# A change to a kernel

A Trainium2 kernel in raw Bass. Each change is traced through the code before it is run; then its result is given, and at the end why.

## The inputs

From the reference program:

~~~python
D_MODEL = 1024
BATCH = 1
SEQ = 512
DEPTH = 2
DEC_BATCH = 8
DEC_SEQ = 4
PAST_LEN = 256
PAGE_SIZE = 128
N_MIXERS = 2
CONV_EXPAND = 2
D_CONV = CONV_EXPAND * D_MODEL
CONV_WIDTH = 31
CONV_STATE = CONV_WIDTH - 1
N_HEADS = 16
HEAD_DIM = D_MODEL // N_HEADS
N_KV_GROUPS = 4
HEADS_PER_GROUP = N_HEADS // N_KV_GROUPS
D_ATTN = N_HEADS * HEAD_DIM
D_KV = N_KV_GROUPS * HEAD_DIM
CMP_BLOCK = 32
CMP_STRIDE = 16
CMP_HIDDEN = 2 * HEAD_DIM
SEL_BLOCK = 64
N_SELECT = 16
WINDOW = 512
N_BRANCH = 3
N_KV_SLOTS = 6
N_PAGED_SLOTS = 4
Q_BLOCK = 64
NSA_IN = 2 * D_ATTN + N_KV_SLOTS * D_KV + N_BRANCH * N_HEADS
N_CONV_LAYERS = (DEPTH + 1) // 2
N_NSA_LAYERS = DEPTH // 2
NORM_EPS = 1e-6
FORCE_SCORE = 1e4
kernel_name = "conformer_conv_nsa_hybrid_step"
_drawn_inputs = setup_inputs
def setup_inputs(seed: int = 0) -> dict:
    key = jax.random.key(seed)
    ks = jax.random.split(key, 24)
    nrm = lambda k, shape, sc: jax.random.normal(k, shape, jnp.float32) * sc
    n_pages = PAST_LEN // PAGE_SIZE
    n_used = DEC_BATCH * n_pages
    n_pool = (5 * n_used + 3) // 4
    perm = jax.random.permutation(ks[0], n_pool)
    page_table = perm[:n_used].reshape(DEC_BATCH, n_pages).astype(jnp.int32)
    win_keep = min(WINDOW, PAST_LEN)
    return {
        "x_prompt": nrm(ks[1], (BATCH, SEQ, D_MODEL), 1.0),
        "x_sample": nrm(ks[2], (DEC_BATCH, DEC_SEQ, D_MODEL), 1.0),
        "cache_kv": nrm(ks[3], (N_NSA_LAYERS, n_pool, PAGE_SIZE, N_PAGED_SLOTS, N_KV_GROUPS, HEAD_DIM), 1.0),
        "state_kv_win": nrm(ks[4], (N_NSA_LAYERS, DEC_BATCH, win_keep, 2, N_KV_GROUPS, HEAD_DIM), 1.0),
        "state_conv": nrm(ks[5], (N_CONV_LAYERS, DEC_BATCH, CONV_STATE, D_CONV), 0.5),
        "page_table": page_table,
        "norm_g": 1.0 + nrm(ks[6], (DEPTH, D_MODEL), 0.02),
        "final_norm_g": 1.0 + nrm(ks[7], (D_MODEL,), 0.02),
        "conv_w_in": nrm(ks[8], (N_CONV_LAYERS, D_MODEL, 3 * D_CONV), D_MODEL ** -0.5),
        "conv_dw_w": nrm(ks[9], (N_CONV_LAYERS, CONV_WIDTH, D_CONV), CONV_WIDTH ** -0.5),
        "conv_dw_b": nrm(ks[10], (N_CONV_LAYERS, D_CONV), 0.02),
        "conv_ln_g": 1.0 + nrm(ks[11], (N_CONV_LAYERS, D_CONV), 0.02),
        "conv_ln_b": nrm(ks[12], (N_CONV_LAYERS, D_CONV), 0.02),
        "conv_w_out": nrm(ks[13], (N_CONV_LAYERS, D_CONV, D_MODEL), D_CONV ** -0.5),
        "nsa_w_in": nrm(ks[14], (N_NSA_LAYERS, D_MODEL, NSA_IN), D_MODEL ** -0.5),
        "nsa_w_out": nrm(ks[15], (N_NSA_LAYERS, D_ATTN, D_MODEL), D_ATTN ** -0.5),
        "nsa_cmp_pe": nrm(ks[16], (N_NSA_LAYERS, 2, CMP_BLOCK, HEAD_DIM), 0.1),
        "nsa_cmp_w1": nrm(ks[17], (N_NSA_LAYERS, 2, CMP_BLOCK, HEAD_DIM, CMP_HIDDEN), (CMP_BLOCK * HEAD_DIM) ** -0.5),
        "nsa_cmp_w2": nrm(ks[18], (N_NSA_LAYERS, 2, CMP_HIDDEN, HEAD_DIM), CMP_HIDDEN ** -0.5),
    }
def setup_inputs(seed=0):
    import zlib
    import numpy as np
    out = dict(_drawn_inputs(seed))
    spreads = {}
    factors = {'final_norm_g': 2.865,
     'conv_dw_b': 3.995,
     'conv_ln_g': 7.023,
     'conv_ln_b': 8.0,
     'nsa_cmp_pe': 3.658}
    for name, (base, spread) in spreads.items():
        noise = np.random.default_rng([zlib.crc32(name.encode()), seed]).standard_normal(out[name].shape)
        drawn = base * np.exp(spread * noise) if base else spread * noise
        out[name] = jnp.asarray(drawn.astype(out[name].dtype))
    for name, factor in factors.items():
        out[name] = (out[name] * factor).astype(out[name].dtype)
    return out
~~~

## The kernel

This version passes the check below. Parts that the changes do not touch are left out, as marked.

~~~python
import numpy as np
import concourse.bass as bass
from concourse import mybir
from contextlib import ExitStack
F32 = mybir.dt.float32
F32R = mybir.dt.float32r
I32 = mybir.dt.int32
ACT = mybir.ActivationFunctionType
ALU = mybir.AluOpType
AX = mybir.AxisListType
P = 128
D = 1024
KT = D // P
NP_, NS_ = 512, 32
T = NP_ + NS_
TA = 256
TB = T - TA
Q = T // 4
SEQS, STEPS = 8, 4
DC = 2048
CT = DC // P
TAPS = 31
STATE = TAPS - 1
PTAPS = 4
PTAPS_LAST = 24
NSH = 4
NCG = 4
GW = NP_ + PTAPS_LAST - NSH
BTAPS = 6
MTAPS = 3
ATAPS = TAPS - PTAPS - BTAPS - MTAPS
ASTEPS = ATAPS - 1
BSTEPS = BTAPS + 2
# ... lines 34 to 40 left out
CSUB = CSTRIDE // 2
# ... lines 42 to 46 left out
VTOK = 2 * GROUPS * HD + GL
VH = VTOK // 2
FT_KV, FT_Q, FT_Z = 8, 8, 8
FT = FT_KV + FT_Q + FT_Z
NKEY = PAST + NS_
# ... lines 52 to 57 stand in the diff
def unit(u):
    m = u // 4
    return u % 4 // 2, m // 2, 2 * (m % 2) + u % 2
def slope_of(i, r):
# ... lines 62 to 65 left out
def build(nc, io):
    ctx = ExitStack()
    with ctx:
        def at(name, shape, offset, dt=F32):
            return nc.alloc_sbuf_tensor_at(name, shape, dt, offset=offset)
        def sem(name):
            return ctx.enter_context(nc.semaphore(name))
        ROW = T * 4
        o = BASE
        X = at("X", [P, KT, T], o); o += KT * ROW
        SM = o; o += 12288
        HR = o; o += KT * ROW
        W1R = o; o += 16384
        G0 = o; o += 2 * KT * ROW
        G1 = o
        NR = 229344 - 4 * ROW
# ... lines 82 to 84 left out
        gains = at("gains", [P, 3, KT], s); s += 96
        lng = at("lng", [P, CT], s); s += 64
        lnb = at("lnb", [P, CT], s); s += 64
        SMT = s
        taps = at("taps", [P, CT, 32], s); s += CT * 128
# ... lines 90 to 97 stand in the diff
        ringAh = at("ringAh", [P, 3, KT, P], W1R, F32R)
        diag = at("diag", [P, 2, PTAPS // NSH, NCG, 32], W1R + 3 * KT * P * 4)
        diag_last = at("diag_last", [P, PTAPS_LAST // NSH, NCG, 32], W1R)
        C = at("C", [P, CT, T], G0)
        s = G1
        Z1 = at("Z1", [P, CT, T], s); s += CT * ROW
        ringA = at("ringA", [P, 2, 3, KT, P], s); RINGA = s
        ringAl = at("ringAl", [P, 2, 3, KT, P], s, F32R)
        s += 2 * 3 * KT * P * 4
        VS = at("VS", [P, CT, SEQS, STATE + STEPS], s); s += CT * SEQS * (STATE + STEPS) * 4
        VP = at("VP", [P, 2, STATE + NP_], s); s += 2 * 2176
        sig = at("sig", [P, 2, T], s); s += 2 * ROW
        acc = at("acc", [P, NP_], s); s += NP_ * 4
# ... lines 111 to 117 stand in the diff
        Ch = at("Ch", [P, CT, T], G1, F32R)
        Cl = at("Cl", [P, CT, T], G0, F32R)
# ... lines 120 to 126 stand in the diff
        s += 2 * NP_ * 4
        rowsel = at("rowsel", [NS_, 2, P], s)
        vcs = at("vcs", [P, GROUPS * HD], s); s += GROUPS * HD * 4
        assert s <= VSR + 17408
        s = VSR + 17408
# ... lines 132 to 137 left out
        KKm = at("KKm", [P, 2, CSUB, GROUPS * 32 + 2], NR)
        cmpm = at("cmpm", [P, CSUB, SEQS * GROUPS, 16], G0)
        S = at("S", [P, 4, NP_], s); s += 4 * NP_ * 4
        assert s <= NR - 2048
        cache_cmp = at("cache_cmp", [P, 2, SEQS * GROUPS, P], G1)
        cache_sel = at("cache_sel", [P, SEQS, NPG, 4 * P], G1)
        s = RINGA - 2048
        KTm = at("KTm", [P, 2, 2, T], s); s += 4 * ROW
# ... lines 146 to 170 left out
        PTA = at("PTA", [P, 2, 2, 2, 2, P], HR)
        PTB = at("PTB", [P, 2, 4, 2, P], HR + 8 * 2 * P * 4)
# ... lines 173 to 207 left out
        ps = ctx.enter_context(nc.psum_tensor("ps", [P, 8, 512], F32))
        def halves(i):
            return ((ps[:, 2 * i, 0:TA], slice(0, TA)), (ps[:, 2 * i + 1, 0:TB], slice(TA, T)))
        def prompt_of(i):
            return ps[:, 2 * i:2 * i + 2, 0:TA]
        def windows(ap, n):
            return bass.AP(ap.tensor, ap.offset, [list(ap.ap[0]), [1, NSH], [1, n]])
        def sample_of(i):
            return ps[:, 2 * i + 1, TA:TB]
# ... lines 217 to 222 left out
        g_in = sem("g_in")
        wA_in = [sem(f"wA_in{i}") for i in range(2)]
        wC_in = [sem(f"wC_in{i}") for i in range(3)]
# ... lines 226 to 228 left out
        squared = sem("squared")
        sq_summed = sem("sq_summed")
# ... lines 231 to 238 left out
        x_again = sem("x_again")
        wAh_ready = sem("wAh_ready")
        wAl_ready = sem("wAl_ready")
        diag_ready = sem("diag_ready")
        taps_done = sem("taps_done")
        ones_set = sem("ones_set")
        gate_done = sem("gate_done")
        lin_done = sem("lin_done")
        z_done = sem("z_done")
        sig_ready = sem("sig_ready")
        z_kept = sem("z_kept")
        tail_kept = sem("tail_kept")
        tap_set = sem("tap_set")
        v_ready = sem("v_ready")
        near_set = sem("near_set")
        near_step = sem("near_step")
        mid_set = sem("mid_set")
        mid_sum = sem("mid_sum")
        kept_step = sem("kept_step")
        pool_step = sem("pool_step")
# ... lines 259 to 266 left out
        wCh_ready = sem("wCh_ready")
# ... lines 268 to 373 left out
        def _(sp):
# ... lines 375 to 383 left out
            sp.dma_start(taps[:], io["taps"]).then_inc(wrep_in, 16)
            for j in range(NCG):
                src = io["taps"][32 * j:32 * j + 32]
                n = CT * 32 - NSH + 1
                sp.dma_start(wrep[:, j].rearrange("p t k -> p (t k)")[:, 0:n], windows(src, n)).then_inc(wrep_in, 16)
            src = io["ident"][0:32, 0:32]
            sp.dma_start(istack[:], bass.AP(src.tensor, src.offset, [list(src.ap[0]), [0, NSH], [1, 32]])).then_inc(wrep_in, 16)
# ... lines 391 to 395 left out
            def spread_taps(c, par, ptaps=PTAPS, strips=range(NCG)):
                sp.wait_ge(v_ready, 2 * c + 1)
                if reaches(c, 1):
                    sp.wait_ge(taps_done, c)
                k0, width = TAPS - ptaps, NP_ + ptaps - NSH
                for j in strips:
                    src = VP[32 * j:32 * j + 32, par, k0:k0 + width]
                    sp.dma_start(G[:, j, 0:width], windows(src, width)).then_inc(g_in, 16)
# ... lines 404 to 408 left out
                spread_taps(2 * j, 0)
                load_wA(2 * j + 2, 0, j)
                spread_taps(2 * j + 1, 1)
                load_wA(2 * j + 3, 1, j)
# ... lines 413 to 429 stand in the diff
            sp.wait_ge(pool_step, 7 * CT)
            for n in range(3):
                sp.dma_start(ringE[:, n], io["w_f"][n]).then_inc(wE_in[n], 16)
            sp.dma_start(wtok[:], io["w_t"]).then_inc(wtok_in, 16)
            sp.wait_ge(out1_done, KT)
            sp.wait_ge(pages_in, 16)
            def load_cache_cmp(i):
                page = sp.value_load(pages[0:1, i:i + 1], min_val=0, max_val=io["cache_cmp"].shape[0] - 1)
                q, pg = divmod(i, NPG)
                for kv in range(2):
                    sp.dma_start(cache_cmp[:, kv, q::SEQS, pg * SEL:(pg + 1) * SEL],
                                 io["cache_cmp"][bass.ds(page, 1), :, kv].rearrange("o p g t -> (o p) g t")).then_inc(cmp_in, 16)
            for n in range(3, FT):
# ... lines 443 to 449 left out
                if n == FT_KV + 3:
# ... lines 451 to 456 left out
                    sp.dma_start(io["v_new"][0:NS_, 4], V[0:NS_, 4, 0:2 * GROUPS * HD]).then_inc(stored, 16)
# ... lines 458 to 487 left out
        def _(pe):
            def add_up(bank, row, first, last, n=Q):
                for j in range(4):
                    mm = nc.tensor.matmul(ps[32 * j:32 * j + 32, bank, 0:n], ones[:, 0:32], row[:, n * j:n * j + n],
                                          start=first, stop=last)
                return mm
# ... lines 494 to 499 left out
            for k in range(KT):
                pe.wait_ge(squared, k + 1)
                add_up(7, sq[:, k % 2], k == 0, k == KT - 1).then_inc(sq_summed, 1)
            pe.wait_ge(rstd_kept, 1)
            for half in range(2):
                for b in range(2):
                    j = 2 * b + half
                    mm = nc.tensor.matmul(ps[:, 6 + b, Q * half:Q * half + Q], ones[32 * j:32 * j + 1, :],
                                          rstd4[32 * j:32 * j + 1, :], start=True, stop=True)
# ... lines 509 to 513 left out
            def split_product(dst_of, wh, wl, xh, xl, first, last):
                for w, x, begins, ends in ((wh, xh, first, False), (wh, xl, False, False), (wl, xh, False, last)):
                    for dst, cols in dst_of:
                        mm = nc.tensor.matmul(dst, w, x[:, cols], start=begins, stop=ends)
                return mm
            def project(c, par, j, pair, done):
                pe.wait_ge(wAl_ready, 3 * c + j + 1)
                for k in range(KT):
                    mm = split_product(halves(pair), ringAh[:, j, k, :], ringAl[:, par, j, k, :],
                                       Hh[:, k, :], Xl[:, k, :], k == 0, k == KT - 1)
                mm.then_inc(done, 1)
            def add_to_mean(c):
# ... lines 526 to 539 stand in the diff
                if reaches(c, 1):
                    pe.wait_ge(sig_ready, c)
                project(c, par, 0, 0, gate_done)
                if reaches(c, 1):
                    add_taps(c - 1, [diag[:, 1 - par, q] for q in range(PTAPS // NSH)])
                    pe.wait_ge(v_ready, 2 * c)
                project(c, par, 1, 1, lin_done)
                if reaches(c, 1):
                    pe.wait_ge(z_kept, c)
                project(c, par, 2, 2, z_done)
            def first_tile():
                for k in range(KT):
                    pe.wait_ge(h1h_ready, k + 1)
                    pe.wait_ge(h1l_ready, k + 1)
                    for j in range(2):
                        if k == 0:
                            pe.wait_ge(wAl_ready, j + 1)
                        mm = split_product(halves(j), ringAh[:, j, k, :], ringAl[:, 0, j, k, :],
                                           Hh[:, k, :], Xl[:, k, :], k == 0, k == KT - 1)
# ... lines 559 to 581 stand in the diff
                return split_product(halves(1 + (n + 1) % 3), ringCh[n % 3][:, k, :], ringCl[:, n % 3, k, :],
                                     Ch[:, k, :], Cl[:, k, :], k == 0, k == CT - 1)
            def sum_x(k):
                pe.wait_ge(squared, KT + CT + k + 1)
                add_up(0, sq[:, k % 2], k == 0, k == KT - 1).then_inc(sq_summed, 1)
            pe.wait_ge(wCh_ready, 2)
# ... lines 588 to 595 left out
            for n in range(2, KT):
                pe.wait_ge(wCh_ready, n + 1)
# ... lines 598 to 675 left out
            for kv in range(2):
# ... lines 677 to 679 left out
                for m in range(CSUB):
                    pe.wait_ge(cmpm_ready, CSUB * kv + m + 1)
                    for a in range(2):
                        w, first, last = W1[:, kv, CSUB * a + m, :], m == a == 0, m == CSUB - 1 and a == 1
# ... lines 684 to 779 left out
            def pv(i, m, half):
                gp, b, late = i // 4, m // 2, m % 2
                bank = 6 + i % 2
# ... lines 783 to 791 left out
                for k in range(2 * half, 2 * half + 2):
                    first = max(k, 2 * late)
                    for j in range(4):
                        v = b * GROUPS * HD + gp * P + 32 * j
                        src = (PTB[:, j // 2, k] if late else PTA[:, b, j // 2, k])[:, first % 2:2, :]
# ... lines 797 to 942 left out
            spread(2, rstd4).then_inc(rstd_ready, 1)
        @block.scalar
        def _(act):
            for k in range(KT):
                act.wait_ge(x_in[k // 2], 16)
                if k >= 2:
                    act.wait_ge(sq_summed, k - 1)
                nc.scalar.activation(sq[:, k % 2, :], X[:, k, :], ACT.Square).then_inc(squared, 1)
            act.wait_ge(ones_set, 3)
            def root(n, cols=Q):
                nc.scalar.activation(scrap[:, 0:1], one[:], ACT.Sqrt)
                act.wait_ge(inv_var, n)
                nc.scalar.activation(rstd4[:, 0:cols], rstd4[:, 0:cols], ACT.Sqrt).then_inc(rstd_kept, 1)
            root(1)
            def high_wA(par, j):
                nc.scalar.activation(ringAh[:, j], ringA[:, par, j], ACT.Copy).then_inc(wAh_ready, 1)
            act.wait_ge(wA_in[0], 16)
            for j in range(3):
                high_wA(0, j)
            for k in range(KT):
# ... lines 963 to 968 stand in the diff
                    act.wait_ge(v_ready, 2 * c - 2)
                nc.scalar.activation(sig[:, par, 0:NP_].rearrange("p (b t) -> p b t", b=2), prompt_of(0), ACT.Sigmoid)
                nc.scalar.activation(sig[:, par, NP_:T], sample_of(0), ACT.Sigmoid).then_inc(sig_ready, 1)
                if next_turn is not None:
                    act.wait_ge(wA_in[1 - par], 16 * next_turn)
                    high_wA(1 - par, 0)
# ... lines 975 to 980 stand in the diff
                    for j in range(2, NCG):
# ... lines 982 to 992 stand in the diff
                        act.wait_ge(kept_step, BSTEPS * (c - 1) + 2)
                    for j in range(MTAPS):
                        tap = ATAPS + j
# ... lines 996 to 1005 stand in the diff
            with act.Fori(1, CT // 2 - 1) as j:
                tile(2 * j, 0, j + 1)
# ... lines 1008 to 1019 stand in the diff
                    act.wait_ge(sq_summed, KT + c - 3)
                nc.scalar.activation(sqc[:, c % 4, :], C[:, c, :], ACT.Square).then_inc(squared, 1)
            root(2)
            nc.scalar.activation(scrap[:, 1:2], one[:], ACT.Silu)
            def high_wC(n):
                if n == 3:
                    act.wait_ge(wCl_first, 3)
                if n >= 3:
                    act.wait_ge(out1_done, n - 2)
# ... lines 1029 to 1034 stand in the diff
                                         bias=lnb[:, c:c + 1]).then_inc(activated, 1)
                if c >= 2:
                    act.wait_ge(c_gated, c - 1)
                    nc.scalar.activation(Ch[:, c - 2, :], C[:, c - 2, :], ACT.Copy).then_inc(ch_ready, 1)
            def square_x(k):
                act.wait_ge(x_added, k + 1)
                act.wait_ge(sq_summed, KT + CT + k - 1)
                nc.scalar.activation(sq[:, k % 2, :], X[:, k, :], ACT.Square).then_inc(squared, 1)
            def high_wE(n):
# ... lines 1044 to 1048 left out
                nc.scalar.activation(ringEh[n % 2][:], ringE[:, n % 3], ACT.Copy).then_inc(wEh_ready, 1)
# ... lines 1050 to 1055 left out
            def high_h(k):
                nc.scalar.activation(Hh[:, k, :], X[:, k, :], ACT.Copy, scale=gains[:, 1, k:k + 1]).then_inc(hh_ready, 1)
# ... lines 1058 to 1077 left out
            for i in range(5):
                rows = slice(0, P) if i < 4 else slice(P - NS_, P)
                act.wait_ge(tok_done, i + 1)
                nc.scalar.activation(V[0:rows.stop - rows.start, i, :].rearrange("p (b n) -> p b n", b=2),
                                     ps[rows, tok_bank(i):tok_bank(i) + 2, 0:VH], ACT.Copy,
                                     scale=rcol[rows, i:i + 1]).then_inc(v_kept, 1)
# ... lines 1084 to 1171 left out
        def _(dve):
            nc.vector.memset(ones[:], 1.0).then_inc(ones_set, 1)
            nc.vector.memset(VP[:, :, 0:STATE], 0.0).then_inc(ones_set, 1)
            nc.vector.memset(one[:], 1.0).then_inc(ones_set, 1)
            def inverse_variance(n, bank, count, done, cols=Q):
                dve.wait_ge(sq_summed, done)
                nc.vector.tensor_scalar(rstd4[:, 0:cols], ps[:, bank, 0:cols], 1.0 / count, EPS,
                                        ALU.mult, ALU.add).then_inc(mean_sq, 1)
                dve.wait_ge(mean_sq, n)
                nc.vector.reciprocal(rstd4[:, 0:cols], rstd4[:, 0:cols]).then_inc(inv_var, 1)
            def normalized(dst, src, gain, factor):
                return nc.vector.scalar_tensor_tensor(quarters(dst), quarters(src), gain, factor, ALU.mult, ALU.mult)
            def low_h1(k):
                dve.wait_ge(h1h_ready, k + 1)
                nc.vector.tensor_tensor(Xl[:, k, :], X[:, k, :], Hh[:, k, :].bitcast(F32), ALU.subtract).then_inc(h1l_ready, 1)
# ... lines 1187 to 1189 left out
            for k in range(KT):
                x2 = X[:, k, :].rearrange("p (b t) -> p b t", b=2)
                nc.vector.scalar_tensor_tensor(x2, x2, gains[:, 0, k:k + 1], ps[:, 6:8, 0:2 * Q],
                                               ALU.mult, ALU.mult).then_inc(h_ready, 1)
                if k >= 1:
                    low_h1(k - 1)
            low_h1(KT - 1)
# ... lines 1197 to 1203 stand in the diff
                    dve.wait_ge(near_step, ASTEPS * c + k - 1)
                nc.vector.scalar_tensor_tensor(acc[:] if k == last else ps[:, 7], src, w, ps[:, 7],
                                               ALU.mult, ALU.add).then_inc(near_step, 1)
            def far_tap(c, par, j):
                k = ATAPS + MTAPS + j
                dst = C[:, c, 0:NP_] if j == BTAPS - 1 else ps[:, 6]
# ... lines 1210 to 1219 stand in the diff
                    dve.wait_ge(tail_kept, c - 1)
                nc.vector.tensor_tensor(VP[:, par, STATE:].rearrange("p (b t) -> p b t", b=2), prompt_of(1),
                                        sig[:, par, 0:NP_].rearrange("p (b t) -> p b t", b=2),
                                        ALU.mult).then_inc(v_ready, 1)
# ... lines 1224 to 1252 stand in the diff
            dve.wait_ge(pool_step, 7 * CT)
# ... lines 1254 to 1259 stand in the diff
            def scale(c):
                nc.vector.tensor_tensor(quarters(C[:, c, :]), quarters(C[:, c, :]), ps[:, 0:4, 0:Q],
                                        ALU.mult).then_inc(scaled, 1)
            for c in range(CT + 4):
                if c < CT:
                    scale(c)
                if c >= 4:
                    dve.wait_ge(ch_ready, c - 3)
                    nc.vector.tensor_tensor(Cl[:, c - 4, :], C[:, c - 4, :], Ch[:, c - 4, :].bitcast(F32),
                                            ALU.subtract).then_inc(cl_ready, 1)
            def low_wC(n):
                dve.wait_ge(wCh_ready, n + 1)
                nc.vector.tensor_tensor(ringCl[:, n % 3], ringC[:, n % 3], ringCh[n % 3][:].bitcast(F32),
                                        ALU.subtract).then_inc(wCl_ready, 1)
            for n in range(KT):
                if n + 3 < KT:
                    low_wC(n + 3)
                if n == 0:
                    dve.wait_ge(x_again, 16)
                dve.wait_ge(out1_done, n + 1)
                nc.vector.tensor_tensor(X[:, n, 0:NP_].rearrange("p (b t) -> p b t", b=2), prompt_of(1 + (n + 1) % 3),
                                        X[:, n, 0:NP_].rearrange("p (b t) -> p b t", b=2), ALU.add)
                nc.vector.tensor_tensor(X[:, n, NP_:T], sample_of(1 + (n + 1) % 3), X[:, n, NP_:T],
                                        ALU.add).then_inc(x_added, 1)
            dve.wait_ge(x_added, KT)
            def low_wE(n):
# ... lines 1286 to 1288 left out
                nc.vector.tensor_tensor(ringEl[:, n % 3], ringE[:, n % 3], ringEh[n % 2][:].bitcast(F32),
                                        ALU.subtract).then_inc(wEl_ready, 1)
# ... lines 1291 to 1526 left out
            def add_out(n):
# ... lines 1528 to 1530 left out
                else:
                    pair = (n - 4) % 3
                    nc.vector.tensor_tensor(split(X[:, n, 0:NP_]), prompt_of(pair), split(X[:, n, 0:NP_]), ALU.add)
                    nc.vector.tensor_tensor(X[:, n, NP_:T], sample_of(pair), X[:, n, NP_:T], ALU.add).then_inc(x2_added, 1)
            for v in range(2 * KT):
# ... lines 1536 to 1541 left out
                if 3 <= v < 15:
                    if v - 3 >= SAMPLE_WIN:
                        sample_keep(v - 3 - 4)
                    elif (v - 3) % 2:
# ... lines 1546 to 1553 left out
            nc.vector.tensor_tensor(X[:, 0:4, NP_:T], ps[:, 6, 0:4 * NS_].rearrange("p (k t) -> p k t", k=4),
                                    X[:, 0:4, NP_:T], ALU.add).then_inc(x2s_added, 1)
            add_out(KT - 1)
            inverse_variance(4, 7, D, 3 * KT + CT)
            dve.wait_ge(rstd_ready, 5)
            dve.wait_ge(x2_added, KT)
            for k in range(KT):
                normalized(X[:, k, :], X[:, k, :], gains[:, 2, k:k + 1], ps[:, 2:6, 0:Q]).then_inc(y_ready, 1)
        @block.gpsimd
# ... lines 1563 to 1579 stand in the diff
                                            ALU.add).then_inc(pool_step, 1)
                pool.wait_ge(pool_step, 7 * c + 6)
                nc.gpsimd.tensor_tensor(C[:, c, NP_:T], prod[:, 0, :], prod[:, 1, :], ALU.add).then_inc(pool_step, 1)
            pool.wait_ge(ones_set, 1)
            def diagonals(c, par, ptaps=PTAPS):
                if ptaps == PTAPS_LAST:
                    pool.wait_ge(gate_done, CT)
                elif reaches(c, 2):
                    pool.wait_ge(taps_done, c - 1)
                n = ptaps // NSH
                dst = diag[:, par] if ptaps == PTAPS else diag_last[:]
                w = wrep[:, :, c, TAPS - ptaps:TAPS:NSH].rearrange("p j q -> p q j").unsqueeze(3)
                nc.gpsimd.tensor_tensor(dst, istack[:].unsqueeze(1).unsqueeze(1).to_broadcast([P, n, NCG, 32]),
                                        w.to_broadcast([P, n, NCG, 32]), ALU.mult).then_inc(diag_ready, 1)
            def low_wA(c, par, j):
                pool.wait_ge(wAh_ready, 3 * c + j + 1)
                nc.gpsimd.tensor_tensor(ringAl[:, par, j], ringA[:, par, j], ringAh[:, j].bitcast(F32),
                                        ALU.subtract).then_inc(wAl_ready, 1)
            def middle(c):
                pool.wait_ge(mid_set, MTAPS * (c + 1))
                for j in range(1, MTAPS):
                    if j == 2:
                        pool.wait_ge(mid_sum, 2 * c + 1)
                    nc.gpsimd.tensor_tensor(mid[0][:], mid[0][:], mid[j][:], ALU.add).then_inc(mid_sum, 1)
            def tile_and_next(c, par):
                low_wA(c + 1, 1 - par, 0)
                low_wA(c + 1, 1 - par, 1)
# ... lines 1607 to 1613 stand in the diff
            low_wA(0, 0, 2)
            pool.wait_ge(wrep_in, 16 * (NCG + 3))
            tile_and_next(0, 0)
            tile_and_next(1, 1)
            with pool.Fori(1, CT // 2 - 1) as j:
                tile_and_next(2 * j, 0)
# ... lines 1620 to 1632 stand in the diff
                pool.wait_ge(activated, c + 1)
                nc.gpsimd.tensor_tensor(C[:, c, :], C[:, c, :], Z1[:, c, :], ALU.mult).then_inc(c_gated, 1)
            for n in range(2):
                pool.wait_ge(wEh_ready, n + 1)
                nc.gpsimd.tensor_tensor(ringEl[:, n], ringE[:, n], ringEh[n][:].bitcast(F32),
                                        ALU.subtract).then_inc(wEl_first, 1)
# ... lines 1639 to 1650 left out
            pool.wait_ge(kept_step, kept_steps_to(CT - 1))
# ... lines 1652 to 1659 left out
            for i, (r, half) in enumerate(((1, 1), (1, 0), (0, 1), (0, 0))):
                rows = slice(HD * r, HD * r + HD)
                nc.gpsimd.tensor_tensor(KL[r][HD * half:HD * half + HD, 0, :, 0:NP_], KTm[rows, 0, :, 0:NP_],
                                        KS[0][rows, r::2, :].bitcast(F32), ALU.subtract).then_inc(kl_ready, 1)
# ... lines 1664 to 1750 left out
def kernel(x_prompt, x_sample, cache_kv, state_kv_win, state_conv, page_table, norm_g, final_norm_g,
# ... lines 1752 to 1755 left out
    A = np.asarray
# ... lines 1757 to 1762 left out
    taps = np.concatenate([A(conv_dw_w)[0], A(conv_dw_b)], axis=0)
# ... lines 1764 to 1802 left out
    io = {}
    for n, a in arrays.items():
        io[n] = nc.dram_tensor(f"in_{n}", a.shape, mybir.dt.from_np(a.dtype), kind="ExternalInput").ap()
    for n, shape in outs.items():
        io[n] = nc.dram_tensor(f"out_{n}", shape, F32, kind="ExternalOutput").ap()
# ... lines 1808 to 1827 left out
~~~

## The check

Each version is built for the chip and then run in the instruction-level simulator with its race detector on. The run must end, and the outputs must be finite and agree with the reference within bounds. A version can fail by a data race, a semaphore race, a deadlock, NaN or inf, wrong values, a read of memory that it has not written, or a refusal by the build. The simulator fills memory that was never written with NaN and refuses most reads of bytes that still belong to an earlier tile.

## Change 1, to the kernel above

~~~diff
--- before.py
+++ after.py
@@ -52,6 +52,8 @@
 BASE = 16512
 def kept_steps_to(c):
     return BSTEPS * c + 1 if isinstance(c, int) and c == CT - 1 else BSTEPS * (c + 1)
+def is_last(c):
+    return isinstance(c, int) and c == CT - 1
 def reaches(i, n):
     return not isinstance(i, int) or i >= n
 SAMPLE_WIN = 8
@@ -90,8 +92,8 @@
         tapc = at("tapc", [P, 2, 32], s); s += 256
         ctail = at("ctail", [P, CT, STATE], s); s += CT * STATE * 4
         SMX = s
-        mean4 = at("mean4", [P, Q], NR)
-        rstd4 = at("rstd4", [P, Q], NR + ROW)
+        mean4 = at("mean4", [P, Q], NR + ROW + 32)
+        rstd4 = at("rstd4", [P, Q], NR + ROW + 32 + Q * 4)
         sq = at("sq", [P, 2, T], NR + 2 * ROW)
         Hh = at("Hh", [P, KT, T], HR, F32R)
         Xl = at("Xl", [P, KT, T], BASE, F32R)
@@ -111,7 +113,10 @@
         prod = at("prod", [P, 32, NS_], s); s += 32 * NS_ * 4
         mid = [at("mid0", [P, NP_], NR + 2 * ROW), at("mid1", [P, NP_], NR + 2 * ROW + NP_ * 4),
                at("mid2", [P, NP_], W1R + 3 * KT * P * 4 + NP_ * 4)]
+        zlast_h = at("zlast_h", [P, KT, P], s, F32R)
+        zlast_l = at("zlast_l", [P, KT, P], s + KT * P * 4, F32R)
         wrep = at("wrep", [P, NCG, CT, 32], s); s += NCG * CT * 32 * 4
+        WC2 = s
         istack = at("istack", [P, 32], s); s += 128
         G = at("G", [P, NCG, GW], s); s += NCG * GW * 4
         assert s <= 229344
@@ -120,7 +125,7 @@
         sqc = at("sqc", [P, 4, T], RINGA + 2 * 3 * KT * P * 4 + 17408)
         ringC = at("ringC", [P, 3, CT, P], RINGA)
         ringCl = at("ringCl", [P, 3, CT, P], RINGA, F32R)
-        ringCh = [at(f"ringCh{i}", [P, CT, P], o, F32R) for i, o in enumerate((HR, W1R, W1R + CT * P * 4))]
+        ringCh = [at(f"ringCh{i}", [P, CT, P], o, F32R) for i, o in enumerate((W1R + CT * P * 4, W1R, WC2))]
         s = VSR = RINGA + 2 * 3 * KT * P * 4
         ringE = at("ringE", [P, 3, KT, P], s); s += 3 * KT * P * 4
         BIAS = s
@@ -413,17 +418,23 @@
             spread_taps(CT - 2, 0)
             spread_taps(CT - 1, 1, PTAPS_LAST, range(0, 2))
             for n in range(KT):
-                if n < 3:
-                    sp.wait_ge(z_done, CT)
+                if n == 0:
+                    sp.wait_ge(lin_done, CT)
+                    sp.wait_ge(g_in, 16 * NCG * CT)
+                elif n == 1:
+                    sp.wait_ge(z_done, CT - 1)
+                elif n == 2:
+                    sp.wait_ge(wAl_ready, 3 * CT)
                 else:
                     sp.wait_ge(out1_done, n - 2)
                 sp.dma_start(ringC[:, n % 3], io["w_c"][n]).then_inc(wC_in[n % 3], 16)
                 if n == 2:
-                    sp.dma_start(X[:], io["x"]).then_inc(x_again, 16)
                     sp.wait_ge(tail_kept, CT)
                     sp.dma_start(io["conv_p"], ctail[:]).then_inc(store_p, 16)
                     sp.wait_ge(v_ready, 2 * CT)
                     sp.dma_start(io["conv_s"], VS[:]).then_inc(store_s, 16)
+                    sp.wait_ge(z_done, CT)
+                    sp.dma_start(X[:], io["x"]).then_inc(x_again, 16)
             for name, tile in (("slopes", slopes), ("dist", dist), ("pe", pe_in), ("w2", W2), ("headsel", headsel), ("rowsel", rowsel)):
                 sp.dma_start(tile[:], io[name]).then_inc(small_in, 16)
             sp.wait_ge(store_s, 16)
@@ -526,14 +537,14 @@
                 pe.wait_ge(kept_step, kept_steps_to(c))
                 pe.wait_ge(pool_step, 7 * c + 7)
                 add_up(0, C[:, c, :], c == 0, c == CT - 1).then_inc(c_summed, 1)
-            def add_taps(c, diags):
+            def add_taps(c, diags, bank=6):
                 pe.wait_ge(diag_ready, c + 1)
                 pe.wait_ge(g_in, 16 * NCG * (c + 1))
-                if reaches(c, 1):
+                if reaches(c, 1) and bank == 6:
                     pe.wait_ge(kept_step, BSTEPS * c)
                 for q, d in enumerate(diags):
                     for j in range(NCG):
-                        mm = nc.tensor.matmul(ps[32 * j:32 * j + 32, 6], d[:, j, :], G[:, j, NSH * q:NSH * q + NP_],
+                        mm = nc.tensor.matmul(ps[32 * j:32 * j + 32, bank], d[:, j, :], G[:, j, NSH * q:NSH * q + NP_],
                                               start=(q == 0), stop=(q == len(diags) - 1))
                 mm.then_inc(taps_done, 1)
             def tile(c, par):
@@ -559,23 +570,53 @@
                         if k == KT - 1:
                             mm.then_inc(gate_done if j == 0 else lin_done, 1)
                 project(0, 0, 2, 2, z_done)
+            def last_tiles():
+                a, b = CT - 2, CT - 1
+                pe.wait_ge(sig_ready, a)
+                project(a, 0, 0, 0, gate_done)
+                add_taps(a - 1, [diag[:, 1, q] for q in range(PTAPS // NSH)])
+                pe.wait_ge(v_ready, 2 * a)
+                project(a, 0, 1, 1, lin_done)
+                pe.wait_ge(sig_ready, b)
+                project(b, 1, 0, 0, gate_done)
+                pe.wait_ge(v_ready, 2 * b)
+                project(b, 1, 1, 1, lin_done)
+                add_taps(a, [diag[:, 0, q] for q in range(PTAPS // NSH)])
+                pe.wait_ge(z_kept, a)
+                project(a, 0, 2, 2, z_done)
+            def z_last(ks):
+                for k in ks:
+                    mm = split_product(halves(1), zlast_h[:, k, :], zlast_l[:, k, :], Hh[:, k, :], Xl[:, k, :],
+                                       k == 0, k == KT - 1)
+                return mm
+            def add_squares(cs):
+                for c in cs:
+                    pe.wait_ge(squared, KT + c + 1)
+                    add_up(0, sqc[:, c % 4], c == 0, c == CT - 1).then_inc(sq_summed, 1)
             first_tile()
-            for c in range(1, CT):
+            for c in range(1, CT - 2):
                 tile(c, c % 2)
+            last_tiles()
             pe.wait_ge(sig_ready, CT)
-            for c in range(9):
+            for c in range(6):
                 add_to_mean(c)
-            add_taps(CT - 1, [diag_last[:, q] for q in range(PTAPS_LAST // NSH)])
-            for c in range(9, CT):
+            add_taps(CT - 1, [diag_last[:, q] for q in range(PTAPS_LAST // NSH)], 1)
+            for c in range(6, CT):
                 add_to_mean(c)
-            pe.wait_ge(z_kept, CT)
+            pe.wait_ge(z_kept, CT - 1)
             pe.wait_ge(mean_ready, 1)
             spread(4, mean4).then_inc(mean_ready, 1)
-            pe.wait_ge(sig_ready, CT)
+            pe.wait_ge(wAl_ready, 3 * CT)
             pe.wait_ge(v_ready, 2 * CT)
-            for c in range(CT):
-                pe.wait_ge(squared, KT + c + 1)
-                add_up(0, sqc[:, c % 4], c == 0, c == CT - 1).then_inc(sq_summed, 1)
+            z_last(range(0, 2))
+            add_squares(range(0, 2))
+            z_last(range(2, 4))
+            add_squares(range(2, 5))
+            z_last(range(4, 6))
+            add_squares(range(5, 8))
+            z_last(range(6, KT)).then_inc(z_done, 1)
+            add_squares(range(8, CT))
+            pe.wait_ge(z_kept, CT)
             pe.wait_ge(rstd_kept, 2)
             spread(0, rstd4).then_inc(rstd_ready, 1)
             def out1(n, k):
@@ -963,6 +1004,10 @@
                 act.wait_ge(h_ready, k + 1)
                 nc.scalar.activation(Hh[:, k, :], X[:, k, :], ACT.Copy).then_inc(h1h_ready, 1)
             act.wait_ge(consts_in, 48)
+            def keep_z(c):
+                act.wait_ge(z_done, c + 1)
+                nc.scalar.activation(Z1[:, c, 0:NP_].rearrange("p (b t) -> p b t", b=2), prompt_of(2), ACT.Silu)
+                nc.scalar.activation(Z1[:, c, NP_:T], sample_of(2), ACT.Silu).then_inc(z_kept, 1)
             def tile(c, par, next_turn):
                 act.wait_ge(gate_done, c + 1)
                 if reaches(c, 2):
@@ -975,6 +1020,8 @@
                     act.wait_ge(lin_done, c + 1)
                     high_wA(1 - par, 1)
                 if next_turn is None:
+                    act.wait_ge(diag_ready, CT)
+                    nc.scalar.activation(zlast_h[:], ringA[:, 1, 2], ACT.Copy).then_inc(wAh_ready, 1)
                     act.wait_ge(v_ready, 2 * c + 1)
                     act.wait_ge(taps_done, c)
                     width = NP_ + PTAPS_LAST - NSH
@@ -982,11 +1029,13 @@
                         src = VP[32 * j:32 * j + 32, par, TAPS - PTAPS_LAST:TAPS - PTAPS_LAST + width]
                         act.dma_start(G[:, j, 0:width], windows(src, width)).then_inc(g_in, 16)
                 act.wait_ge(v_ready, 2 * c + 2)
-                act.wait_ge(tap_set, c + 1)
+                if not is_last(c):
+                    act.wait_ge(tap_set, c + 1)
                 if reaches(c, 1):
                     act.wait_ge(near_step, ASTEPS * c)
-                nc.scalar.activation(ps[:, 7], VP[:, par, 0:NP_], ACT.Identity, scale=tapc[:, par, 0:1],
-                                     bias=tapc[:, par, TAPS:TAPS + 1]).then_inc(near_set, 1)
+                w = taps[:, c] if is_last(c) else tapc[:, par]
+                nc.scalar.activation(ps[:, 7], VP[:, par, 0:NP_], ACT.Identity, scale=w[:, 0:1],
+                                     bias=w[:, TAPS:TAPS + 1]).then_inc(near_set, 1)
                 if next_turn is not None:
                     if reaches(c, 1):
                         act.wait_ge(mid_sum, 2 * c)
@@ -996,10 +1045,8 @@
                         nc.scalar.activation(mid[j][:], VP[:, par, tap:tap + NP_], ACT.Copy,
                                              scale=tapc[:, par, tap:tap + 1]).then_inc(mid_set, 1)
                 nc.scalar.activation(ctail[:, c, :], VP[:, par, NP_:NP_ + STATE], ACT.Copy).then_inc(tail_kept, 1)
-                act.wait_ge(z_done, c + 1)
-                nc.scalar.activation(Z1[:, c, 0:NP_].rearrange("p (b t) -> p b t", b=2), prompt_of(2), ACT.Silu)
-                nc.scalar.activation(Z1[:, c, NP_:T], sample_of(2), ACT.Silu).then_inc(z_kept, 1)
-                if next_turn is not None:
+                if not (isinstance(c, int) and c >= CT - 2):
+                    keep_z(c)
                     high_wA(1 - par, 2)
             tile(0, 0, 1)
             tile(1, 1, 2)
@@ -1008,12 +1055,17 @@
                 tile(2 * j + 1, 1, j + 2)
             tile(CT - 2, 0, CT // 2)
             tile(CT - 1, 1, None)
-            for n in range(2):
+            keep_z(CT - 2)
+            for n in range(3):
                 act.wait_ge(wC_in[n], 16)
-                if n == 1:
+                if n == 0:
+                    act.wait_ge(taps_done, CT - 1)
+                    act.wait_ge(mid_sum, 2 * CT - 2)
+                    act.wait_ge(kept_step, BSTEPS * (CT - 2) + 2)
+                elif n == 1:
                     act.wait_ge(taps_done, CT)
                 nc.scalar.activation(ringCh[n][:], ringC[:, n], ACT.Copy).then_inc(wCh_ready, 1)
-            act.wait_ge(z_kept, CT)
+            act.wait_ge(z_kept, CT - 1)
             for c in range(CT):
                 act.wait_ge(centered, c + 1)
                 if c >= 4:
@@ -1029,6 +1081,9 @@
                 act.wait_ge(wC_in[n % 3], 16 * (n // 3 + 1))
                 nc.scalar.activation(ringCh[n % 3][:], ringC[:, n % 3], ACT.Copy).then_inc(wCh_ready, 1)
             for c in range(CT + 2):
+                if c == 4:
+                    act.wait_ge(z_kept, CT)
+                    nc.scalar.activation(Z1[:, CT - 1, :], Z1[:, CT - 1, :], ACT.Silu)
                 if c < CT:
                     act.wait_ge(scaled, c + 1)
                     nc.scalar.activation(C[:, c, :], C[:, c, :], ACT.Silu, scale=lng[:, c:c + 1],
@@ -1197,7 +1252,7 @@
             dve.wait_ge(wrep_in, 16 * (NCG + 3))
             dve.wait_ge(ones_set, 2)
             def near_tap(c, par, k, last):
-                src, w = VP[:, par, k:k + NP_], tapc[:, par, k:k + 1]
+                src, w = VP[:, par, k:k + NP_], (taps[:, c, k:k + 1] if is_last(c) else tapc[:, par, k:k + 1])
                 if k == 1:
                     dve.wait_ge(near_set, c + 1)
                 else:
@@ -1210,10 +1265,11 @@
                 dve.wait_ge(kept_step, BSTEPS * c + j + 2)
                 nc.vector.scalar_tensor_tensor(dst, VP[:, par, k:k + NP_], tapc[:, par, k:k + 1], ps[:, 6],
                                                ALU.mult, ALU.add).then_inc(kept_step, 1)
-            def tile(c, par, ntaps=ATAPS):
+            def set_taps(c, par):
                 if reaches(c, 2):
                     dve.wait_ge(pool_step, 7 * c - 7)
                 nc.vector.tensor_copy(tapc[:, par, :], taps[:, c, :]).then_inc(tap_set, 1)
+            def values(c, par):
                 dve.wait_ge(sig_ready, c + 1)
                 dve.wait_ge(lin_done, c + 1)
                 if reaches(c, 2):
@@ -1224,29 +1280,43 @@
                 nc.vector.tensor_tensor(VS[:, c, :, STATE:], sample_of(1).rearrange("p (s t) -> p s t", s=SEQS),
                                         sig[:, par, NP_:T].rearrange("p (s t) -> p s t", s=SEQS),
                                         ALU.mult).then_inc(v_ready, 1)
-                if reaches(c, 1):
-                    dve.wait_ge(near_step, ASTEPS * c)
-                    dve.wait_ge(taps_done, c)
-                    nc.vector.tensor_tensor(ps[:, 6], acc[:], ps[:, 6], ALU.add).then_inc(kept_step, 1)
-                    dve.wait_ge(kept_step, BSTEPS * (c - 1) + 1)
-                    dve.wait_ge(mid_sum, 2 * c)
-                    nc.vector.tensor_tensor(ps[:, 6], mid[0][:], ps[:, 6], ALU.add).then_inc(kept_step, 1)
-                dve.wait_ge(tap_set, c + 1)
+            def join(c):
+                dve.wait_ge(near_step, ASTEPS * c)
+                dve.wait_ge(taps_done, c)
+                nc.vector.tensor_tensor(ps[:, 6], acc[:], ps[:, 6], ALU.add).then_inc(kept_step, 1)
+                dve.wait_ge(kept_step, BSTEPS * (c - 1) + 1)
+                dve.wait_ge(mid_sum, 2 * c)
+                nc.vector.tensor_tensor(ps[:, 6], mid[0][:], ps[:, 6], ALU.add).then_inc(kept_step, 1)
+            def convolve(c, par, ks, last):
+                if not is_last(c):
+                    dve.wait_ge(tap_set, c + 1)
                 dve.wait_ge(v_ready, 2 * c + 1)
-                for k in range(1, ntaps):
-                    near_tap(c, par, k, ntaps - 1)
+                for k in ks:
+                    near_tap(c, par, k, last)
                     if k <= BTAPS and reaches(c, 1):
                         far_tap(c - 1, 1 - par, k - 1)
+            def tile(c, par):
+                set_taps(c, par)
+                values(c, par)
+                if reaches(c, 1):
+                    join(c)
+                convolve(c, par, range(1, ATAPS), ATAPS - 1)
             tile(0, 0)
             tile(1, 1)
             with dve.Fori(1, CT // 2 - 1) as j:
                 tile(2 * j, 0)
                 tile(2 * j + 1, 1)
-            tile(CT - 2, 0)
-            tile(CT - 1, 1, TAPS - PTAPS_LAST)
+            set_taps(CT - 2, 0)
+            values(CT - 2, 0)
+            join(CT - 2)
+            convolve(CT - 2, 0, range(1, 10), ATAPS - 1)
+            values(CT - 1, 1)
+            convolve(CT - 2, 0, range(10, ATAPS), ATAPS - 1)
+            join(CT - 1)
+            convolve(CT - 1, 1, range(1, TAPS - PTAPS_LAST), TAPS - PTAPS_LAST - 1)
             dve.wait_ge(near_step, ASTEPS * (CT - 1) + TAPS - PTAPS_LAST - 1)
             dve.wait_ge(taps_done, CT)
-            nc.vector.tensor_tensor(C[:, CT - 1, 0:NP_], acc[:], ps[:, 6], ALU.add).then_inc(kept_step, 1)
+            nc.vector.tensor_tensor(C[:, CT - 1, 0:NP_], acc[:], ps[:, 1], ALU.add).then_inc(kept_step, 1)
             dve.wait_ge(c_summed, CT)
             nc.vector.tensor_scalar(mean4[:], ps[:, 0, 0:Q], 1.0 / DC, None, ALU.mult).then_inc(mean_ready, 1)
             dve.wait_ge(mean_ready, 2)
@@ -1254,6 +1324,9 @@
             for c in range(CT):
                 nc.vector.tensor_tensor(quarters(C[:, c, :]), quarters(C[:, c, :]), ps[:, 4:8, 0:Q],
                                         ALU.subtract).then_inc(centered, 1)
+            dve.wait_ge(z_done, CT)
+            nc.vector.tensor_copy(Z1[:, CT - 1, 0:NP_].rearrange("p (b t) -> p b t", b=2), prompt_of(1))
+            nc.vector.tensor_copy(Z1[:, CT - 1, NP_:T], sample_of(1)).then_inc(z_kept, 1)
             inverse_variance(2, 0, DC, KT + CT)
             dve.wait_ge(rstd_ready, 2)
             dve.wait_ge(squared, KT + CT)
@@ -1563,17 +1636,19 @@
         def _(pool):
             def tile(c, par):
                 pool.wait_ge(v_ready, 2 * c + 2)
-                pool.wait_ge(tap_set, c + 1)
+                if not is_last(c):
+                    pool.wait_ge(tap_set, c + 1)
+                wc = taps[:, c] if is_last(c) else tapc[:, par]
                 if reaches(c, 1):
                     pool.wait_ge(pool_step, 7 * c)
                 for s0 in range(STEPS):
                     win = VS[:, c, :, s0:s0 + TAPS].rearrange("p s k -> p k s")
                     dst = prod[:, 0:TAPS, s0:NS_:STEPS]
-                    w = tapc[:, par, 0:TAPS].unsqueeze(2).to_broadcast([P, TAPS, SEQS])
+                    w = wc[:, 0:TAPS].unsqueeze(2).to_broadcast([P, TAPS, SEQS])
                     op = nc.gpsimd.tensor_tensor(dst, win, w, ALU.mult)
                 op.then_inc(pool_step, 1)
                 nc.gpsimd.tensor_tensor(prod[:, TAPS, :], ones[:, 0:NS_],
-                                        tapc[:, par, TAPS:TAPS + 1].to_broadcast([P, NS_]), ALU.mult).then_inc(pool_step, 1)
+                                        wc[:, TAPS:TAPS + 1].to_broadcast([P, NS_]), ALU.mult).then_inc(pool_step, 1)
                 for i, n in enumerate((16, 8, 4, 2)):
                     pool.wait_ge(pool_step, 7 * c + 2 + i)
                     nc.gpsimd.tensor_tensor(prod[:, 0:n, :], prod[:, 0:n, :], prod[:, n:2 * n, :],
@@ -1607,7 +1682,8 @@
                 diagonals(c, par)
                 tile(c, par)
                 middle(c)
-                low_wA(c + 1, 1 - par, 2)
+                if not (isinstance(c, int) and c == CT - 2):
+                    low_wA(c + 1, 1 - par, 2)
             low_wA(0, 0, 0)
             low_wA(0, 0, 1)
             pool.wait_ge(h1l_ready, KT - 2)
@@ -1620,13 +1696,11 @@
                 tile_and_next(2 * j + 1, 1)
             tile_and_next(CT - 2, 0)
             diagonals(CT - 1, 1, PTAPS_LAST)
+            pool.wait_ge(wAh_ready, 3 * CT)
+            nc.gpsimd.tensor_tensor(zlast_l[:], ringA[:, 1, 2], zlast_h[:].bitcast(F32), ALU.subtract).then_inc(wAl_ready, 1)
             tile(CT - 1, 1)
             for n in range(3):
-                pool.wait_ge(wCh_ready, min(n + 1, 2))
-                if n == 2:
-                    pool.wait_ge(wC_in[2], 16)
-                    nc.gpsimd.tensor_copy(ringCh[2][:], ringC[:, 2]).then_inc(wCh_ready, 1)
-                    pool.wait_ge(wCh_ready, 3)
+                pool.wait_ge(wCh_ready, n + 1)
                 nc.gpsimd.tensor_tensor(ringCl[:, n], ringC[:, n], ringCh[n][:].bitcast(F32),
                                         ALU.subtract).then_inc(wCl_first, 1)
             for c in range(CT):
~~~

### Trace

1. Hunks in diff order.
 - `is_last(c)` is added.
 - `mean4` moves to NR+ROW+32, `rstd4` to 544 bytes after it.
 - `zlast_h`/`zlast_l` lie over `wrep`; `WC2` marks its end.
 - `ringCh` becomes (W1R+8192, W1R, WC2).
 - SP: waits for `ringC` loads 0 to 2 change; the `X` reload moves behind `z_done` CT.
 - PE: `add_taps` gets a bank; tiles 14 and 15 are reordered; z of tile 15 is deferred to banks 2 and 3, between the squares.
 - ACT: `keep_z` split out, `zlast_h`, taps of tile 15 read from `taps`, three `ringCh` copies, late Silu.
 - DVE: tile split into parts, `values(15)` early, bank 1 in the last add, z copied to `Z1`.
 - Pool: `taps` for tile 15, `zlast_l`, no `ringCh[2]` copy.

2. Bytes. ROW=2176, HR=46208, W1R=63616, G0=80000, G1=114816, RINGA=149632, VS=174208, VP=191616, sig=195968, acc=200320, prod=202368, wrep=206464 to 214656, istack to 214784, G to 223296, NR=220640, sq=224992. `zlast_h` and `zlast_l` fill exactly 206464 to 214656. `ringCh[2]` is 214656 to 222848, and `mean4` starts at 222848, `rstd4` at 223392, ending at 223936. No overlap between those three. The limit 229344 is not approached by the new names.

3. Does `mean4` (222848 to 223392) meet G's tail? It is written after `c_summed` CT. PE increments that after `add_taps(15)`, G's last reader. Ordered.

4. `zlast_h` over `wrep`: the last reader is `diagonals(15)`. ACT waits `diag_ready` 16 first; Pool's `zlast_l` follows `wAh_ready` 48. Counts: c=0..14 give 45, tile 15 gives j=0,1 for 47, the new copy 48. `wAl_ready` likewise reaches 48, with `low_wA(15,..,2)` skipped at c=14. `project(14,..,2)` needs 45, which Pool gives in tile 13. The counts agree.

5. `ringCh[0]`, 71808 to 80000, covers `ringAh[:,2]` (to 75904), `diag` and `mid2` (77952 to 80000). ACT passes `keep_z(14)`, so `z_done` 15: `ringAh[:,2]` is read. `taps_done` 15 closes `diag`; `mid_sum` 30 closes `mid2`. `ringCh[1]` covers `ringAh[:,0:2]` and `diag_last`; `taps_done` 16 comes after both uses on PE. `ringCh[2]` covers istack and G, behind the same wait.

6. `ringC` slots. Slot 0 is par 0 j=0,1: `lin_done` 16 follows tile 14's gate and lin. Slot 1 is par 0 j=2 and par 1 j=0: `z_done` 15 follows both. Slot 2 is par 1 j=1,2: lin 15 is done and `wAl_ready` 48 follows Pool's read of j=2, itself after ACT's read. Closed.

7. Can the PE order in `last_tiles` lock up? Gate 15 needs `sig_ready` 15 and `wAl_ready` 46, fed by ACT tile 14 after `gate_done` 15. Lin 15 needs `v_ready` 30 from `values(14)` and weight count 47, which Pool gives after ACT's copy behind `lin_done` 15. `add_taps(14)` needs `kept_step` 112: `join(14)` makes 106, and k=1..6 within `range(1, 10)` make 112, before DVE stops in `values(15)`. That needs `sig_ready` 16, which ACT gives from `gate_done` 16 and `v_ready` 28. z of 14 needs `z_kept` 14, from tile 13. No cycle.

8. Does `values(15)` overwrite VP par 1 too soon? Tile 13's readers: the DVE taps are covered by the `near_step` wait of tile 14's tap 8, met by tap 7, which is issued after the last far tap of tile 13; ACT's reads, up to the ctail copy, are covered by `tail_kept` 14, and the G DMA by `taps_done` 14, waited in `join(14)`. Its PSUM source, banks 2 and 3, is next written by `z_last`, behind `v_ready` 32.

9. Middle of DVE: k=10..17 of tile 14 use bank 7 only, while PE writes bank 6; `join(15)` waits near 255, `taps_done` 15, then `kept_step` 113 and `mid_sum` 30. Convolve 15, k=1..6, gives near 261 and kept 120. The last add gives 121, equal to `kept_steps_to(15)`.

10. Bank 1 for the last taps: its earlier content is gate 15, read by ACT; PE waits `sig_ready` CT. `add_up` uses bank 0, so the mean's first flag clears another bank. The Trainium skill (PSUM) limits the clearing to bank and quadrant, so interleaved z in banks 2,3 and squares in bank 0 keep their sums.

11. Tile 15's weights from `taps`: is ACT ordered after the DMA, having no `wrep_in` wait here? It waits `v_ready` 32, raised by DVE after `wrep_in`. Index 31 exists in the 32-wide row. Nobody printed waits `tap_set` 16. Later loads over the small region sit behind `out1_done` 5.

12. `z_last` reads `Hh` and `Xl`. No `ringCh` lies at HR now, and the `X` reload follows `z_done` 16. SP stops there with all three `ringC` loads issued, so ACT is not starved. `squared`/`sq_summed`: z ends after square 7; ACT may run to c=11. DVE finishes centering, then waits `z_done` 16, which depends on nothing later in DVE.

13. `z_kept` has two writers. Its 16th increment follows `z_done` 16, which PE issues after waiting `z_kept` 15, so no wait for 15 can be met by DVE. `spread(0, rstd4)` over banks 0 to 3 waits `z_kept` 16. `spread(4, mean4)` over 4 to 7 waits `z_kept` 15 and `mean_ready`, after bank 6 and 7 readers.

14. `Z1[:, 15]`: DVE copies PSUM to SBUF, legal; ACT applies Silu at c=4 after `z_kept` 16. Pool reads it after `activated` 16, later in ACT's strict FIFO. The value is Silu(z) as before.

15. `wCh_ready` is now raised by ACT alone, 1 to 3, and Pool waits n+1. `high_wC(3)` still waits `wCl_first` 3 and `out1_done` 1.

16. Later tenants: where `ringEh` lies and what `high_wE` waits are left out. Slot 0 at W1R+8192 is now read through out1 of n=6 rather than the n=5 of the old slot there, and the region below NR is also busy longer. The printed lines show no conflict.

17. Forecast. Nothing printed breaks. The riskiest new access is `ringCh[0]` over `ringAh[:,2]`, `diag` and `mid2`, closed by `keep_z(14)`'s `z_done` wait with `taps_done` 15 and `mid_sum` 30. Residual doubt sits in the unprinted tenants of W1R and of the range ending at NR. A pass is expected.

Verdict before the run: it passes the check (chance of passing: 77 in 100).

### Result

The version passed the check. It also gave the right result on a Trainium2 chip.

## Why change 1 passed

A near version failed with a data race:

~~~text
RaceCondition: Single-core race (core 0)
READ(tapc_56) without proper synchronization with prior op WRITE(tapc_56) which is DVE instruction #411, but this READ is only synchronized with DVE instructions through #410.
Prior Instruction I-9376 : DVE TensorCopy wait:S[pool_step]>=98 out=[dt.float32@tapc_56_set+32:[[64, 128], [1, 32]]] in=[dt.float32@taps_55_set+480:[[512, 128], [1, 32]]]  update:S[tap_set]++1
[cut]
~~~

From that version to this one (the hunks that bear on the fault; one other is left out):

~~~diff
--- before.py
+++ after.py
@@ -1028,9 +1030,11 @@
                         act.dma_start(G[:, j, 0:width], windows(src, width)).then_inc(g_in, 16)
                 act.wait_ge(v_ready, 2 * c + 2)
-                act.wait_ge(tap_set, c + 1)
+                if not is_last(c):
+                    act.wait_ge(tap_set, c + 1)
                 if reaches(c, 1):
                     act.wait_ge(near_step, ASTEPS * c)
-                nc.scalar.activation(ps[:, 7], VP[:, par, 0:NP_], ACT.Identity, scale=tapc[:, par, 0:1],
-                                     bias=tapc[:, par, TAPS:TAPS + 1]).then_inc(near_set, 1)
+                w = taps[:, c] if is_last(c) else tapc[:, par]
+                nc.scalar.activation(ps[:, 7], VP[:, par, 0:NP_], ACT.Identity, scale=w[:, 0:1],
+                                     bias=w[:, TAPS:TAPS + 1]).then_inc(near_set, 1)
                 if next_turn is not None:
                     if reaches(c, 1):
@@ -1249,5 +1253,5 @@
             dve.wait_ge(ones_set, 2)
             def near_tap(c, par, k, last):
-                src, w = VP[:, par, k:k + NP_], tapc[:, par, k:k + 1]
+                src, w = VP[:, par, k:k + NP_], (taps[:, c, k:k + 1] if is_last(c) else tapc[:, par, k:k + 1])
                 if k == 1:
                     dve.wait_ge(near_set, c + 1)
@@ -1285,5 +1289,6 @@
                 nc.vector.tensor_tensor(ps[:, 6], mid[0][:], ps[:, 6], ALU.add).then_inc(kept_step, 1)
             def convolve(c, par, ks, last):
-                dve.wait_ge(tap_set, c + 1)
+                if not is_last(c):
+                    dve.wait_ge(tap_set, c + 1)
                 dve.wait_ge(v_ready, 2 * c + 1)
                 for k in ks:
@@ -1305,5 +1310,4 @@
             values(CT - 2, 0)
             join(CT - 2)
-            set_taps(CT - 1, 1)
             convolve(CT - 2, 0, range(1, 10), ATAPS - 1)
             values(CT - 1, 1)
@@ -1633,5 +1637,7 @@
             def tile(c, par):
                 pool.wait_ge(v_ready, 2 * c + 2)
-                pool.wait_ge(tap_set, c + 1)
+                if not is_last(c):
+                    pool.wait_ge(tap_set, c + 1)
+                wc = taps[:, c] if is_last(c) else tapc[:, par]
                 if reaches(c, 1):
                     pool.wait_ge(pool_step, 7 * c)
@@ -1639,9 +1645,9 @@
                     win = VS[:, c, :, s0:s0 + TAPS].rearrange("p s k -> p k s")
                     dst = prod[:, 0:TAPS, s0:NS_:STEPS]
-                    w = tapc[:, par, 0:TAPS].unsqueeze(2).to_broadcast([P, TAPS, SEQS])
+                    w = wc[:, 0:TAPS].unsqueeze(2).to_broadcast([P, TAPS, SEQS])
                     op = nc.gpsimd.tensor_tensor(dst, win, w, ALU.mult)
                 op.then_inc(pool_step, 1)
                 nc.gpsimd.tensor_tensor(prod[:, TAPS, :], ones[:, 0:NS_],
-                                        tapc[:, par, TAPS:TAPS + 1].to_broadcast([P, NS_]), ALU.mult).then_inc(pool_step, 1)
+                                        wc[:, TAPS:TAPS + 1].to_broadcast([P, NS_]), ALU.mult).then_inc(pool_step, 1)
                 for i, n in enumerate((16, 8, 4, 2)):
                     pool.wait_ge(pool_step, 7 * c + 2 + i)
~~~

The delicate place is `tapc[:, 1]`. During `convolve(CT - 2, 0, range(1, 10), ...)` the calls `far_tap(c - 1, 1 - par, k - 1)` still work for tile 13. For k = 1..6 they read `tapc[:, 1, 21:27]`, which must hold tile 13's weights. In this version nothing refills that half: tile 15 has no `set_taps`, and `w = taps[:, c] if is_last(c) else tapc[:, par]`, with its counterparts in `near_tap` and Pool's `tile`, reads `taps` directly.

The near version called `set_taps(CT - 1, 1)` between `join(CT - 2)` and that convolve. The message names this write: `tapc_56_set+32` is parity 1, `taps_55_set+480` is tile 15 (15 x 32), and `pool_step>=98` is 7 x 15 - 7. The reader is not named. It is likely `far_tap(13, 1, 0)`, which waits `kept_step` 8 x 13 + 2 = 106. The second add of `join(14)`, directly before the copy, gives that count, matching "through #410". The rule fits the message: a read needs a wait or an explicit drain covering the preceding write, even when both are on DVE. A wait alone would still have given tile 13 tile 15's far weights; this follows from the code, not run.

The trace in hindsight. The forecast was right. Recounting confirms the byte map of step 2, the `wAl_ready` 45, 47 and 48 of step 4, and steps 7 and 9 (112, 255, 261, 120, 121). Steps 4 to 7 and 13 carry most of the pass. Step 11 came nearest the delicate place: it ordered the new `taps` reads after the DMA and noted that nobody printed waits `tap_set` 16. It did not say that tile 13's six far taps still read `tapc[:, 1]` in tile 14's convolve, which is why tile 15 cannot refill it there. Step 16 rested on left-out lines about `ringEh` and `high_wE`; the pass settles that doubt for the checker, and the chip's right result agrees.

To carry over. When software-pipelined stages are reordered and a double-buffered weight tile is refilled earlier, list the deferred readers of the older tile with the same parity, here the far taps two tiles back, and check both their order and whose values they need.
